# A change to a kernel

A Trainium2 kernel in raw Bass. Each change is traced through the code before it is run; then its result is given, and at the end why.

## The inputs

From the reference program:

~~~python
D_MODEL = 1024
BATCH = 1
SEQ = 512
DEPTH = 1
RET_HEADS = 4
RET_DK = 128
RET_DV = 256
RET_CHUNK = 128
DIFF_HEADS = 4
DIFF_DK = 128
DIFF_DV = 256
Q_BLOCK = 128
ROPE_THETA = 10000.0
N_GROUPS = 4
EXPERTS_PER_GROUP = 8
N_EXPERTS = 32
TOP_K = 2
D_EXPERT = 512
MOE_BLOCK = 128
EPS = 1e-6
RET_QK = 512
RET_V = 1024
DIFF_QK = 1024
DIFF_V = 1024
IN_OFFSETS = (512, 1024, 2048, 3072, 4096, 5120, 6144, 7168)
D_IN = 8192
CHUNK = 64
D_MIX = D_MODEL
ATTN_HEADS = 8
ATTN_KV_HEADS = 2
HEAD_DIM = 64
ATTN_GROUP = ATTN_HEADS // ATTN_KV_HEADS
WINDOW = 128
WIN_CHUNKS = WINDOW // CHUNK
BAND = (WIN_CHUNKS + 1) * CHUNK
D_ATTN = ATTN_HEADS * HEAD_DIM
D_KV = ATTN_KV_HEADS * HEAD_DIM
POOL_WINDOWS = (2, 4, 8, 16)
POOL_GROUPS = len(POOL_WINDOWS)
D_POOL = D_MIX - D_ATTN
POOL_GROUP_DIM = D_POOL // POOL_GROUPS
D_IN_2 = D_ATTN + 2 * D_KV + D_POOL
REL_BUCKETS = 32
REL_MAX_DIST = 128
PEER_KEYS = 128
PEER_EXPERTS = PEER_KEYS * PEER_KEYS
PEER_HEADS = 8
PEER_TOPK = 16
def setup_inputs(seed=0):
    out = dict(first_inputs(seed))
    for name, value in second_inputs(seed + 1).items():
        if name != "x":
            out[name + "_2"] = value
    return out
def setup_inputs(seed=0):
    import zlib
    import numpy as np
    out = dict(_drawn_inputs(seed))
    spreads = {}
    factors = {'lam_q1': 3.571,
     'lam_k1': 4.196,
     'lam_q2': 3.612,
     'lam_k2': 2.946,
     'diff_norm': 4.716,
     'b_router_group': 16.313,
     'b_router_expert': 4.253,
     'norm_final': 2.711,
     'norm1_g_2': 4.753,
     'q_norm_g_2': 8.0,
     'k_norm_g_2': 8.0,
     'attn_sinks_2': 8.0,
     'pool_scale_2': 14.675,
     'norm2_g_2': 64.0,
     'rel_bias_2': 4.399}
    for name, (base, spread) in spreads.items():
        noise = np.random.default_rng([zlib.crc32(name.encode()), seed]).standard_normal(out[name].shape)
        drawn = base * np.exp(spread * noise) if base else spread * noise
        out[name] = __import__('jax').numpy.asarray(drawn.astype(out[name].dtype))
    for name, factor in factors.items():
        out[name] = (out[name] * factor).astype(out[name].dtype)
    return out
~~~

## The kernel

This version passes the check below. Parts that the changes do not touch are left out, as marked.

~~~python
from contextlib import ExitStack
import concourse.bass as bass
from concourse import mybir
F32 = mybir.dt.float32
F32R = mybir.dt.float32r
I32 = mybir.dt.int32
U32 = mybir.dt.uint32
ACT = mybir.ActivationFunctionType
ALU = mybir.AluOpType
AX = mybir.AxisListType
P = 128
T = 512
TT = T // P
D = 1024
DC = D // P
# ... lines 16 to 20 left out
SLAB = 4096
# ... lines 22 to 34 left out
DENSE = T - P
GATE_TOKENS = 32
# ... lines 37 to 40 left out
S_MOE = 22
# ... lines 42 to 51 left out
        self.sem, self.n = sem, 0
# ... lines 53 to 76 left out
        for half in range(2):
# ... lines 78 to 85 left out
        src = m.weights[s] if isinstance(s, int) else m.weights[bass.ds(s, 1)].rearrange("a p n -> (a p) n")
# ... lines 87 to 116 left out
    def _(sp):
        load_halves(m, sp, first + 2, min(last + 3, S_MOE))
    @block.gpsimd
    def _(pool):
        for s in range(first + 1, min(last + 2, S_MOE)):
            pool_low(m, pool, s, 0)
def three_passes(pe, out, w, x, start, stop):
    pe.matmul(out, w[0], x[0], start=start, stop=False)
    pe.matmul(out, w[0], x[1], start=False, stop=False)
    return pe.matmul(out, w[1], x[0], start=False, stop=stop)
# ... lines 127 to 148 left out
def split_acts(m, act, dve, source, high, low, counts, ahead=0):
# ... lines 150 to 159 left out
        block = own.enter_context(nc.Block(no_gpsimd_drain=True))
        first, last = jobs[0][0], jobs[-1][0]
        @block.sync
        def _(sp):
            for s in range(first + 2, min(last + 3, S_WQ)):
                load_halves(m, sp, s, s + 1)
        @block.gpsimd
        def _(pool):
            for s in range(first + 1, min(last + 2, S_WQ)):
                pool_low(m, pool, s, s % 2)
        @block.tensor
        def _(pe):
            if source is not None:
                pe.wait_ge(acts_low, DC)
            for s, acts, _, _, _ in jobs:
                pe_features(m, pe, s, acts)
        @block.scalar
        def _(act):
            if source is not None:
                for k in range(DC):
                    act.activation(jobs[0][1][0][:, k, :], source[:, k, :], ACT.Copy).then_inc(acts_high, 1)
            for s in range(first, min(last + 1, S_WQ - 1)):
                for j in range(4):
                    act_high(m, act, s + 1, j, (s + 1) % 2)
# ... lines 184 to 203 left out
        sb = lambda name, shape, dt=F32: own.enter_context(nc.sbuf_tensor(name, shape, dt))
# ... lines 205 to 233 left out
        block = own.enter_context(nc.Block(no_gpsimd_drain=True))
        d = m.dram
        loads = [(c_row[:, :], d.c.to_broadcast([P, D])), (b_ada[:, :], d.b_ada),
                 (pos[:, :], d.positions.to_broadcast([P, T])), (m.const[:, :], d.const),
                 (m.vec[:, :, :], d.vec), (m.dn[:, :], d.diff_norm), (m.small[:, :], d.small),
                 (m.sinks[:, :], d.sinks.to_broadcast([P, SWA_HEADS])), (rel[:, :], d.rel_bias),
                 (buckets[:, :], d.buckets)]
        loads += [(lam_in[:, i, :], a.to_broadcast([P, P])) for i, a in enumerate(d.lams)]
        @block.sync
        def _(sp):
            for s in range(4):
                if s >= 3:
                    sp.wait_ge(m.ada_used, s - 2)
                sp.dma_start(ada[:, s % 3, :], d.w_ada[s]).then_inc(ada_loaded[s % 3], 16)
            sp.dma_start(m.xT[:, :, :], d.x).then_inc(xin, 16)
            sp.wait_ge(xin, 16)
# ... lines 250 to 271 left out
        def _(pe):
            pe.wait_ge(wide_ready, 1)
            pe.wait_ge(small, 16 * len(loads))
            for h in range(SWA_HEADS):
                if h >= 4:
                    pe.wait_ge(dist_sb, h - 3)
                pe.matmul(m.bank[h % 4][:, 0:VEC], rel_wide[:, h, :], buckets[:, :],
                          start=True, stop=True).then_inc(dist_mm, 1)
# ... lines 280 to 318 left out
    chain = lambda instruction: m.chain(dve, instruction)
# ... lines 320 to 322 left out
def stage_norm(nc, m, name, src, dst, scale, work=None):
    work = dst if work is None else work
    squares, total, root, scaled = m.norm_sems
# ... lines 326 to 328 left out
        rstd = own.enter_context(nc.sbuf_tensor(name + "_rstd", [P, T], F32))
        block = own.enter_context(nc.Block(no_gpsimd_drain=True))
        @block.scalar
        def _(act):
            for k in range(DC):
                act.activation(work[:, k, :], src[:, k, :], ACT.Square).then_inc(squares, 1)
            act.wait_ge(total, n + 1)
            act.activation(rstd[:, :], m.bank[4][:, :], ACT.Sqrt, bias=m.eps[:, :], scale=1.0 / D).then_inc(root, 1)
        @block.tensor
        def _(pe):
            for k in range(DC):
                pe.wait_ge(squares, n * DC + k + 1)
                mm = pe.matmul(m.bank[4][:, :], m.ones, work[:, k, :], start=(k == 0), stop=(k == DC - 1))
            mm.then_inc(total, 1)
        @block.vector
        def _(dve):
            dve.wait_ge(root, n + 1)
            m.chain(dve, dve.reciprocal(rstd[:, :], rstd[:, :]))
            for k in range(DC):
                dve.scalar_tensor_tensor(out=dst[:, k, :], in0=src[:, k, :], scalar=scale[:, k:k + 1],
                                         in1=rstd[:, :], op0=ALU.mult, op1=ALU.mult).then_inc(scaled, 1)
def stage_norm_split(nc, m, name, src, dst, scale, shift=None, first=None):
    squares, total, root, scaled = m.norm_sems
    n = m.norms
    m.norms += 1
    high, low = dst
    with ExitStack() as own:
        rstd = own.enter_context(nc.sbuf_tensor(name + "_rstd", [P, T], F32))
        work = own.enter_context(nc.sbuf_tensor(name + "_work", [P, DC, T], F32))
        rounded = m.sem(name + "_rounded")
        block = own.enter_context(nc.Block(no_gpsimd_drain=True))
        @block.sync
        def _(sp):
            if first is not None:
                load_halves(m, sp, first, first + 2)
        @block.gpsimd
        def _(pool):
            if first is not None:
                pool_low(m, pool, first, 0)
# ... lines 368 to 384 left out
        def _(pe):
            for k in range(DC):
                pe.wait_ge(squares, n * DC + k + 1)
                mm = pe.matmul(m.bank[4][:, :], m.ones, work[:, k, :], start=(k == 0), stop=(k == DC - 1))
            mm.then_inc(total, 1)
# ... lines 390 to 408 left out
        block = own.enter_context(nc.Block(no_gpsimd_drain=True))
        half = P // 2
        split_ahead(m, nc, block, rotated[0][0], values[-1][0])
        @block.tensor
        def _(pe):
            for s, _, _ in rotated:
                pe_features(m, pe, s, acts)
            for s, _ in values:
                pe_tokens(m, pe, s, acts)
        @block.vector
        def _(dve):
            chain = lambda instruction: m.chain(dve, instruction)
            for s, dst, chunk in rotated:
                for j in range(4):
                    m.wait_product(dve, s, j)
                    acc = m.bank[j]
                    dve.tensor_tensor(straight[:, :], acc[:, :], m.rot_cos[:, :], ALU.mult)
                    dve.tensor_tensor(crossed[0:half, :], acc[half:P, :], m.rot_sin[half:P, :], ALU.mult)
                    chain(dve.tensor_tensor(crossed[half:P, :], acc[0:half, :], m.rot_sin[0:half, :], ALU.mult))
                    chain(dve.tensor_tensor(dst[:, chunk + j, :], straight[:, :], crossed[:, :], ALU.add))
                    dve.sem_inc(m.emptied, 1)
        @block.scalar
        def _(act):
            for s, _, _ in rotated:
                for j in range(4):
                    act_high(m, act, s + 1, j, 0)
            m.wait_emptied(act, 4 * len(rotated))
            for s, column in values:
                for j in range(4):
                    act_high(m, act, s + 1, j, 0)
                m.wait_product(act, s, 3)
                for j in range(TT):
                    act.activation(vals[:, j, column:column + 512], m.bank[j][:, :], ACT.Copy).then_inc(m.emptied, 1)
# ... lines 442 to 454 left out
        sb = lambda name, shape: own.enter_context(nc.sbuf_tensor(name, shape, F32))
# ... lines 456 to 462 left out
        block = own.enter_context(nc.Block(no_gpsimd_drain=True))
# ... lines 464 to 467 left out
        def _(sp):
            sp.dma_start(decay[:, :, :], m.dram.decay).then_inc(s.decay, 16)
            sp.wait_ge(s.decay, 16)
# ... lines 471 to 497 left out
        def _(act):
            for h in range(HEADS):
                head_norm_act(m, act, o_banks[h % 2], ss_bank, squares, std, h, s)
# ... lines 501 to 522 left out
    gates = {"times_silu": ACT.Silu, "sigmoid": ACT.Sigmoid}
# ... lines 524 to 528 left out
        block = own.enter_context(nc.Block(no_gpsimd_drain=True))
        tiles = [(job, j) for job in jobs for j in range(4)]
        h0 = m.act_splits
        first, last = jobs[0][0], jobs[-1][0]
# ... lines 533 to 553 left out
        def _(pool):
            for s in range(first + 1, min(last + 2, S_MOE)):
                pool_low(m, pool, s, 0)
        @block.tensor
        def _(pe):
            for s, acts, needed, _, _, _ in jobs:
                if needed:
                    pe.wait_ge(low_count, h0 + needed)
                pe_features(m, pe, s, acts)
# ... lines 563 to 638 left out
        sb = lambda name, shape: own.enter_context(nc.sbuf_tensor(name, shape, F32))
# ... lines 640 to 648 left out
        block = own.enter_context(nc.Block(no_gpsimd_drain=True))
# ... lines 650 to 775 left out
def stage_route(nc, m, xT, hT, scale, shift):
    E = EXPERTS
    squares, total, root, scaled = m.norm_sems
    norm = m.norms
    m.norms += 1
    with ExitStack() as own:
        sb = lambda name, shape, dt=F32: own.enter_context(nc.sbuf_tensor("rt_" + name, shape, dt))
        rstd = sb("rstd", [P, T])
# ... lines 784 to 809 left out
        pair_f, second_f = sb("pair_f", [P, BLOCKS]), sb("second_f", [P, BLOCKS])
# ... lines 811 to 819 stand in the diff
        iota = m.const[:, C_IOTA:C_IOTA + P]
        flat = lambda tile: tile[:, :, :].rearrange("p k t -> p (k t)")
        @block.sync
        def _(sp):
            sp.dma_start(w_r[:, :, :], d.w_router).then_inc(loads, 16)
            sp.dma_start(b_r[:, :], d.b_router.to_broadcast([P, 36])).then_inc(loads, 16)
            load_first_expert(m, sp)
# ... lines 827 to 834 stand in the diff
                if t >= 1:
                    pe.wait_ge(rows_ready, 2 * t)
# ... lines 837 to 871 left out
        def _(act):
            for k in range(DC):
                act.activation(hT[:, k, :], xT[:, k, :], ACT.Square).then_inc(squares, 1)
            act.wait_ge(total, norm + 1)
            act.activation(rstd[:, :], m.bank[4][:, :], ACT.Sqrt, bias=m.eps[:, :], scale=1.0 / D).then_inc(root, 1)
# ... lines 877 to 882 stand in the diff
                for i in range(2):
                    act.wait_ge(turned, 2 * t + i + 1)
                    act.activation(rows[:, t % 2, i * 512:(i + 1) * 512], m.bank[5 + i][:, :], ACT.Copy).then_inc(rows_ready, 1)
            act.wait_ge(gx_ready, 1)
            act.activation(gexp[:, :, :], gexp[:, :, :], ACT.Exp).then_inc(gx_done, 1)
            act.activation(m.pair_w[:, 1, :], m.pair_w[:, 1, :], ACT.Exp).then_inc(gx_done, 1)
        @block.vector
        def _(dve):
# ... lines 891 to 938 left out
            src = over[:, :]
            a = 0
            step = 1
            while step < E:
                dve.tensor_copy(scan[:, a, 0:step], src[:, 0:step])
                chain(dve.tensor_tensor(scan[:, a, step:E], src[:, step:E], src[:, 0:E - step], ALU.add))
                src = scan[:, a, :]
# ... lines 946 to 969 left out
            dve.sem_inc(placed, 1)
# ... lines 971 to 974 left out
            dve.wait_ge(table, 1)
# ... lines 976 to 981 stand in the diff
            chain(dve.tensor_scalar(m.pair_w[:, 0, :], m.pair_w[:, 1, :], 1.0, None, ALU.add))
# ... lines 983 to 985 left out
def stage_experts(nc, m):
    F = 512
    E = EXPERTS
    COUNT = 3 * E
# ... lines 990 to 996 stand in the diff
        hid = sb("hid", [P, F])
# ... lines 998 to 1005 stand in the diff
        block = own.enter_context(nc.Block(no_gpsimd_drain=True))
# ... lines 1007 to 1023 left out
        def slabs_before(p):
            return 4 * (S_MOE + p)
        @block.sync
        def _(sp):
            for p in range(2, COUNT):
                for h in range(2):
                    if p >= 3:
                        sp.wait_ge(m.lows, slabs_before(p - 3) + 2 * h + 2)
                    sp.dma_start(raw(p, h), m.weights[slab_at[p]][:, h * half:(h + 1) * half]).then_inc(m.moe_loaded[p % 3][h], 16)
            e = sp.value_load(m.steer[0:1, 0:1], min_val=0, max_val=EXPERTS - 1)
            for i in range(2):
                sp.wait_ge(m.lows, slabs_before(COUNT + i - 3) + 4)
                sp.dma_start(m.over_w[i], m.weights[bass.ds(e * 3 + (S_MOE + i), 1)].rearrange("a p n -> (a p) n")
                             ).then_inc(m.over_gu[0], 16)
        @block.gpsimd
        def _(pool):
            def gather(i, where, sem):
                pool.indirect_dma_start(
                    out=where, out_offset=None, in_=d.h_rows,
                    in_offset=bass.IndirectOffsetOnAxis(ap=m.tokens[:, i:i + 1], axis=0),
                    bounds_check=T - 1, oob_is_err=False).then_inc(sem, 16)
            def store(i):
                pool.wait_ge(y_sb, 2 * i + 2)
# ... lines 1047 to 1056 stand in the diff
            for i in range(2):
                gather(E + i, m.over_x[:, i, :], m.over_x_in[i])
# ... lines 1059 to 1064 left out
        def _(pe):
# ... lines 1066 to 1079 left out
            def into_hidden(i, p, bank, h):
                pe.wait_ge(m.lows, slabs_before(p) + 2 * h + 2)
                for k in range(4 * h, 4 * h + 4):
                    at, cols = slice(k * P, (k + 1) * P), slice(k * F, (k + 1) * F)
# ... lines 1084 to 1098 left out
            def down(i):
# ... lines 1100 to 1103 left out
                for k in range(4):
                    if k % 2 == 0:
                        pe.wait_ge(m.lows, slabs_before(p) + k + 2)
                    for n in range(2):
                        at, cols = slice(k * P, (k + 1) * P), slice(k * D + n * F, k * D + (n + 1) * F)
# ... lines 1109 to 1126 left out
        def _(act):
            def highs(p):
                if p >= 2:
                    act.wait_ge(m.products, slabs_before(p - 1))
                for h in range(2):
                    wait_raw(act, p, h)
                    act.activation(m.high[:, p % 2, h * half:(h + 1) * half], raw(p, h), ACT.Copy).then_inc(m.highs, 2)
            def turned(i):
# ... lines 1135 to 1144 left out
            def hidden(i):
                act.wait_ge(hidt_mm, i + 1)
                if i >= 1:
                    act.wait_ge(m.products, slabs_before(at_down(i - 1) + 1))
                act.activation(hid_high[:, :], m.bank[6][:, :], ACT.Copy).then_inc(hidt_high, 1)
            def out(i):
                if i >= 2:
                    act.wait_ge(y_out[i % 2], 16 * (i // 2))
                act.wait_ge(m.products, slabs_before(at_down(i) + 1))
# ... lines 1154 to 1160 stand in the diff
            for i in range(E):
                if i + 1 < E:
                    highs(at_gate(i + 1))
# ... lines 1164 to 1174 left out
        def _(dve):
            def low(p, h):
                part = slice(h * half, (h + 1) * half)
                dve.wait_ge(m.highs, slabs_before(p) + 2 * h + 2)
                dve.tensor_tensor(m.low[:, p % 2, part], raw(p, h), m.high[:, p % 2, part].bitcast(F32),
                                  ALU.subtract).then_inc(m.lows, 2)
            def turned(i):
# ... lines 1182 to 1186 left out
            def hidden(i):
                dve.wait_ge(gated, i + 1)
                dve.wait_ge(m.products, slabs_before(at_up(i) + 1))
                if i >= 1:
                    dve.wait_ge(hidt_mm, i)
                dve.tensor_tensor(hid[:, :], gate[:, :], m.bank[1][:, :], ALU.mult).then_inc(hid_ready, 1)
# ... lines 1193 to 1206 stand in the diff
                if i + 1 < E:
                    low(at_gate(i + 1), 0)
                    low(at_gate(i + 1), 1)
                hidden(i)
                low(at_down(i), 0)
# ... lines 1212 to 1218 left out
def stage_combine(nc, m, xT):
    with ExitStack() as own:
        rows = own.enter_context(nc.sbuf_tensor("cmb_rows", [P, 2, 2, D], F32))
        arrived = [m.sem(f"cmb_in{i}") for i in range(2)]
        mixed, turned, added = (m.sem(f"cmb_{v}") for v in ("mixed", "turned", "added"))
        block = own.enter_context(nc.Block(no_gpsimd_drain=True))
        @block.sync
        def _(sp):
            for t in range(TT):
                if t >= 2:
                    sp.wait_ge(turned, 2 * (t - 1))
                for k in range(2):
                    first = k * T + t * P
                    sp.dma_start(rows[:, t % 2, k, :], m.dram.y_rows[first:first + P, :]).then_inc(arrived[t % 2], 16)
# ... lines 1233 to 1252 left out
        def _(pe):
            for t in range(TT):
                pe.wait_ge(mixed, t + 1)
                if t >= 2:
                    pe.wait_ge(added, DC * (t - 1))
                for k in range(DC):
                    mm = pe.transpose(m.bank[2 * (t % 2) + k // 4][:, (k % 4) * P:(k % 4 + 1) * P],
                                      rows[:, t % 2, 0, k * P:(k + 1) * P], m.ident)
                    if k % 4 == 3:
                        mm.then_inc(turned, 1)
# ... lines 1263 to 1265 left out
        sb = lambda name, shape: own.enter_context(nc.sbuf_tensor("in2_" + name, shape, F32))
# ... lines 1267 to 1271 left out
        block = own.enter_context(nc.Block(no_gpsimd_drain=True))
        heads = [(S_IN2, j) for j in range(4)] + [(S_IN2 + 2, 0)]
        @block.sync
        def _(sp):
            load_halves(m, sp, S_IN2 + 2, S_IN2 + 5)
        @block.gpsimd
        def _(pool):
            for s in range(S_IN2 + 1, S_IN2 + 4):
                pool_low(m, pool, s, s % 2)
# ... lines 1281 to 1357 left out
def stage_window(nc, m, qT, kT, vals, d_pool, cat):
    with ExitStack() as own:
        sb = lambda name, shape: own.enter_context(nc.sbuf_tensor("swa_" + name, shape, F32))
# ... lines 1361 to 1368 left out
        loads, scores, shifted, exped, probs, turned, turned_sb, out_ready, out_sb, sinks_e, pooled, scored = (
            m.sem(f"swa_{v}") for v in ("loads", "scores", "shifted", "exped", "probs", "turned", "turned_sb", "out",
                                        "out_sb", "sinks", "pooled", "scored"))
        block = own.enter_context(nc.Block(no_gpsimd_drain=True))
        d = m.dram
        @block.sync
        def _(sp):
            for h in range(H):
                sp.dma_start(bias[:, h, :], d.bias_band[h]).then_inc(loads, 16)
            sp.dma_start(pool_w[:, :, :], d.pool_w).then_inc(loads, 16)
            sp.wait_ge(loads, 16 * (H + 1))
# ... lines 1380 to 1425 left out
        def _(act):
# ... lines 1427 to 1434 left out
            for u, (t, half) in enumerate(units):
                if u + 1 < len(units):
                    exponents(u + 1)
                first = first_key(t) // P
# ... lines 1439 to 1487 left out
def stage_peer(nc, m, h, xT):
    H, K, N = PH, TOPK, PK
    RING, ROWS_AHEAD = 4, 5
# ... lines 1491 to 1497 stand in the diff
    ADD_AT = 4
    QUADS = GATE_TOKENS // 4
    high_in, low_in = h
    d = m.dram
    iota = m.const[:, C_IOTA:C_IOTA + P]
    squares, total, root, scaled = m.norm_sems
# ... lines 1504 to 1511 left out
    with ExitStack() as own:
        sb = lambda name, shape, dt=F32: own.enter_context(nc.sbuf_tensor("pe_" + name, shape, dt))
        raw = sb("raw", [P, RING, D])
        high = sb("high", [P, RING, D], F32R)
        low = sb("low", [P, RING, D], F32R)
        with ExitStack() as part:
            pb = lambda name, shape, dt=F32: part.enter_context(nc.sbuf_tensor("pe_" + name, shape, dt))
            work, rstd = pb("work", [P, DC, T]), pb("rstd", [P, T])
        with ExitStack() as part:
            pb = lambda name, shape, dt=F32: part.enter_context(nc.sbuf_tensor("pe_" + name, shape, dt))
            sc = pb("sc", [P, TT, 2 * H, N])
        with ExitStack() as part:
            pb = lambda name, shape, dt=F32: part.enter_context(nc.sbuf_tensor("pe_" + name, shape, dt))
            gt = pb("gt", [P, 2, DENSE // GATE_TOKENS, 8, GATE_TOKENS])
            coef = pb("coef", [P, 4, DENSE])
        table = sb("table", [P, 2, N, GATE_TOKENS])
# ... lines 1528 to 1537 left out
        rows = sb("rows", [P, ROWS_AHEAD, D])
        with ExitStack() as part:
            pb = lambda name, shape, dt=F32: part.enter_context(nc.sbuf_tensor("pe_" + name, shape, dt))
# ... lines 1541 to 1550 left out
        row_gate, row_act, row_coef = sb("row_gate", [P, N]), sb("row_act", [P, N]), sb("row_coef", [P, N])
        e_turned = sb("e_turned", [P, 3, DENSE])
        gl = sb("gl", [P, 2, 4, DENSE])
# ... lines 1554 to 1557 left out
        (highs, lows_pool, lows_dve, done, bank_free, rounded, h_lows, keys_in, q_ready, scored, score_sb, ranked, placed,
         exp_ready, exp_done, turned, turned_sb, row_mm, row_sb, hot_ready, gated, gates_mm, gates_sb, dots, acted,
         weighed, adds, summed, coef_ready, coef_highs, coef_lows, out_ready, stored) = (
            m.sem(f"pe_{x}") for x in (
                "highs", "lows_pool", "lows_dve", "done", "bank_free", "rounded", "h_lows", "keys_in", "q_ready", "scored",
                "score_sb", "ranked", "placed", "exp_ready", "exp_done", "turned", "turned_sb", "row_mm", "row_sb",
                "hot_ready", "gated", "gates_mm", "gates_sb", "dots", "acted", "weighed", "adds", "summed", "coef_ready",
                "coef_highs", "coef_lows", "out_ready", "stored"))
        done_out = m.sem("pe_done_out")
# ... lines 1567 to 1572 stand in the diff
            else:
                engine.wait_ge(lows_dve, g + 1 - BY_POOL)
        @block.sync
        def _(sp):
            for g in range(CHUNKS):
                if g >= RING:
                    wait_low(sp, g - RING)
# ... lines 1580 to 1586 stand in the diff
            for k in range(DC):
                sp.wait_ge(done_out, k + 1)
                sp.dma_start(d.out[:, k, :], xT[:, k, :]).then_inc(stored, 16)
            sp.wait_ge(stored, 16 * DC)
        @block.gpsimd
        def _(pool):
# ... lines 1593 to 1597 left out
            for r in range(2 * N):
# ... lines 1599 to 1605 left out
                pool.indirect_dma_start(
                    out=rows[:, r % ROWS_AHEAD, :], out_offset=None, in_=d.u_rows if r < N else d.v_rows,
                    in_offset=bass.IndirectOffsetOnAxis(ap=place[:, k:k + 1], axis=0)).then_inc(row_in[r % ROWS_AHEAD], 16)
        @block.tensor
        def _(pe):
            def features(g, first, width):
                slot = g % RING
                wait_low(pe, g)
                if g >= 3:
                    pe.wait_ge(bank_free, g - 2)
                for k in range(DC):
                    at = slice(k * P, (k + 1) * P)
                    mm = three_passes(pe, m.bank[g % 3][:, 0:width], [high[:, slot, at], low[:, slot, at]],
                                      [high_in[:, k, first:T], low_in[:, k, first:T]], k == 0, k == DC - 1)
                mm.then_inc(done, 1)
# ... lines 1621 to 1635 left out
            def gates(b):
# ... lines 1637 to 1644 left out
                    mm.then_inc(gates_mm, 1)
            for k in range(DC):
# ... lines 1647 to 1655 stand in the diff
                        pe.matmul(out, high_in[:, k, 0:P].bitcast(F32), m.ident, start=True, stop=False)
                        mm = pe.matmul(out, low_in[:, k, 0:P].bitcast(F32), m.ident, start=False, stop=True)
# ... lines 1658 to 1662 left out
            for u in range(N):
                features(U0 + u, P, DENSE)
# ... lines 1665 to 1676 stand in the diff
                slot = g % RING
# ... lines 1678 to 1685 stand in the diff
                        mm.then_inc(out_ready, 1)
                if v < N - 1:
                    mm.then_inc(done, 1)
# ... lines 1689 to 1693 left out
        def _(act):
# ... lines 1695 to 1709 left out
            def table_out_of(b):
                for quad in (2 * b, 2 * b + 1):
                    block_of, at = quad // QUADS, quad % QUADS
                    if at == 0 and block_of >= 2:
                        act.wait_ge(table_out[block_of % 2], 16 * (block_of // 2))
                    act.wait_ge(gates_mm, quad + 1)
                    act.activation(table[:, block_of % 2, :, 4 * at:4 * at + 4].rearrange("p e c -> p c e"),
                                   m.bank[3 + quad % 4][:, :].rearrange("p (c e) -> p c e", e=N), ACT.Copy).then_inc(gates_sb, 1)
# ... lines 1718 to 1733 stand in the diff
                    act.wait_ge(done, V0 + 4 * (n - 1))
                act.activation(coef_high[n % 2], coef[:, :, :], ACT.Copy).then_inc(coef_highs, 1)
            for k in range(DC):
                act.activation(work[:, k, :], xT[:, k, :], ACT.Square).then_inc(squares, 1)
# ... lines 1738 to 1757 left out
            for u in range(N):
                g, n, j = U0 + u, u // 4, u % 4
                act.wait_ge(done, g + 1)
                if j == 0 and n >= 2:
# ... lines 1762 to 1778 stand in the diff
                while mult < BATCHES and batch_at(mult) + 1 <= u:
                    gate_batch(mult)
                    mult += 1
# ... lines 1782 to 1795 stand in the diff
                    coef_round(n + 1)
                if n + 3 < N // 4:
                    bring(n + 3)
                for j in range(4):
                    if V0 + 4 * n + j + RING < CHUNKS:
                        split(V0 + 4 * n + j + RING)
        @block.vector
        def _(dve):
# ... lines 1804 to 1879 left out
            def hots(b):
# ... lines 1881 to 1886 left out
                for i in range(2):
                    last = dve.tensor_tensor(hot[:, b % 2, i, :, :], bcast(iota, 1, HOT),
# ... lines 1889 to 1895 left out
            def add_row(k):
# ... lines 1897 to 1901 left out
                else:
                    dve.wait_ge(adds, k - 1)
                    dve.scalar_tensor_tensor(out=sums[:, k % 2, :], in0=rows[:, slot, :], scalar=row_coef[:, k:k + 1],
                                             in1=sums[:, k % 2, :], op0=ALU.mult, op1=ALU.add).then_inc(adds, 1)
            def product(n):
# ... lines 1907 to 1913 stand in the diff
            def coef_rest(n):
                dve.wait_ge(coef_highs, n + 1)
                dve.tensor_tensor(coef_low[n % 2], coef[:, :, :], coef_high[n % 2].bitcast(F32), ALU.subtract
# ... lines 1917 to 1928 stand in the diff
            dve.wait_ge(row_sb, 1)
# ... lines 1930 to 1949 stand in the diff
                    take(V0 + v + 3)
# ... lines 1951 to 1961 left out
def stage_overflow(nc, m):
    F = 512
    with ExitStack() as own:
        sb = lambda name, shape, dt=F32: own.enter_context(nc.sbuf_tensor("ov_" + name, shape, dt))
        xT = sb("xT", [P, D])
# ... lines 1967 to 1972 left out
        x, x_in, gu_in = m.over_x, m.over_x_in, m.over_gu
        down_in = [m.sem(f"ov_down{i}") for i in range(2)]
        xt_mm, xt_sb, gu, gated, hid_ready, hidt_mm, hidt_sb, y_mm, y_sb, y_out = (
            m.sem(f"ov_{v}") for v in ("xt_mm", "xt_sb", "gu", "gated", "hid", "hidt_mm", "hidt_sb", "y_mm", "y_sb", "y_out"))
        block = own.enter_context(nc.Block(no_gpsimd_drain=True))
# ... lines 1978 to 2079 left out
def program(nc, d):
    with ExitStack() as ctx:
# ... lines 2082 to 2085 left out
        m.sem = lambda name: nc.alloc_semaphore(name=name)
        keep = lambda name, shape, dt=F32: ctx.enter_context(nc.sbuf_tensor(name, shape, dt))
        m.psum = ctx.enter_context(nc.psum_tensor("psum", [P, 8, 512], F32))
        m.bank = [m.psum[:, i, :] for i in range(8)]
        m.tile_final, m.finals = held("tile_final"), 0
        m.acts_high, m.acts_low, m.act_splits = held("acts_high"), held("acts_low"), 0
        m.half_loaded = [held(f"half_loaded{i}") for i in range(4)]
        m.highs, m.lows = held("slab_highs"), held("slab_lows")
        m.products = held("products")
        m.chain = Chain(held("vector_order"))
        m.emptied, m.emptied_after = held("banks_emptied"), 0
        m.gate_ready, m.gate_used, m.gates = held("gate_ready"), held("gate_used"), 0
# ... lines 2098 to 2103 left out
        m.before = m.const[:, C_BEFORE:C_BEFORE + P]
        m.vec = keep("vec", [P, 5, DC])
# ... lines 2106 to 2114 left out
        m.tokens = keep("tokens", [P, BLOCKS], I32)
# ... lines 2116 to 2118 left out
        m.xT = keep("xT", [P, DC, T])
        xT = m.xT
        before_stages = nc.snapshot_sems()
        with ExitStack() as first:
# ... lines 2123 to 2152 left out
            with ExitStack() as parts:
                do = [parts.enter_context(nc.sbuf_tensor(name, [P, DC, T], F32R)) for name in ("do_high", "do_low")]
                other = parts.enter_context(nc.sbuf_tensor("diff_gate", [P, DC, T], F32))
                stage_linear(nc, m, "mix_out", [
# ... lines 2157 to 2159 left out
                    (S_OUT, h, 2 * DC, "add_scaled", (xT, 0, m.mod[:, 16:24]), None),
                    (S_OUT + 1, h, 2 * DC, "add_scaled", (xT, 4, m.mod[:, 16:24]), None)], source=(roT, do[0], do[1]))
        block_one = ctx.enter_context(ExitStack())
# ... lines 2163 to 2175 stand in the diff
        block_one.close()
# ... lines 2177 to 2179 left out
        with ExitStack() as second:
# ... lines 2181 to 2186 left out
            with ExitStack() as attention:
# ... lines 2188 to 2190 left out
                with ExitStack() as pool:
                    poolT = pool.enter_context(nc.sbuf_tensor("pooled", [P, 4, T], F32))
# ... lines 2193 to 2290 left out
    d.h_rows = scratch("h_rows", (T, D))
    d.y_rows = scratch("y_rows", (2 * T, D))
    d.gelu = scratch("gelu_rows", (PK // 4, P, 4, DENSE))
    d.gates = scratch("gates_rows", (DENSE // GATE_TOKENS, P, PK, GATE_TOKENS))
# ... lines 2295 to 2300 left out
~~~

## The check

Each version is built for the chip and then run in the instruction-level simulator with its race detector on. The run must end, and the outputs must be finite and agree with the reference within bounds. A version can fail by a data race, a semaphore race, a deadlock, NaN or inf, wrong values, a read of memory that it has not written, or a refusal by the build. The simulator fills memory that was never written with NaN and refuses most reads of bytes that still belong to an earlier tile.

## Change 1, to the kernel above

~~~diff
--- before.py
+++ after.py
@@ -811,9 +811,9 @@
         whose = sb("whose", [P, 2, 8])
         whose_t = sb("whose_t", [P, 8, E])
         rows = sb("rows", [P, 2, D])
-        loads, shifted, lg, gx_ready, gx_done, hot_ready, ranked, placed, table, turned, rows_ready = (
+        loads, shifted, lg, gx_ready, gx_done, hot_ready, ranked, placed, table, turned, rows_ready, cleared, named = (
             m.sem(f"rt_{x}") for x in ("loads", "shifted", "lg", "gx_ready", "gx_done", "hot", "ranked", "placed", "table",
-                                       "turned", "rows"))
+                                       "turned", "rows", "cleared", "named"))
         rows_out = [m.sem(f"rt_rows_out{i}") for i in range(2)]
         block = own.enter_context(nc.Block(no_gpsimd_drain=True))
         d = m.dram
@@ -827,8 +827,24 @@
             for t in range(TT):
                 sp.wait_ge(rows_ready, 2 * (t + 1))
                 sp.dma_start(d.h_rows[t * P:(t + 1) * P, :], rows[:, t % 2, :]).then_inc(rows_out[t % 2], 16)
+        @block.gpsimd
+        def _(pool):
+            pool.memset(m.moe_x[:, :, :], 0.0).then_inc(cleared, 1)
+            pool.memset(m.over_x[:, :, :], 0.0).then_inc(cleared, 1)
+            half = SLAB // 2
+            for h in range(2):
+                pool.wait_ge(m.highs, 4 * S_MOE + 2 * h + 2)
+                pool.tensor_tensor(m.low[:, 0, h * half:(h + 1) * half], m.half_slab[:, h, :],
+                                   m.high[:, 0, h * half:(h + 1) * half].bitcast(F32), ALU.subtract).then_inc(m.lows, 2)
+            pool.wait_ge(cleared, 2)
             for i in range(2):
-                sp.wait_ge(rows_out[i], 16 * TT // 2)
+                pool.wait_ge(rows_out[i], 16 * TT // 2)
+            pool.wait_ge(named, 1)
+            for i in range(2):
+                pool.indirect_dma_start(
+                    out=m.moe_x[:, i, :], out_offset=None, in_=d.h_rows,
+                    in_offset=bass.IndirectOffsetOnAxis(ap=m.tokens[:, i:i + 1], axis=0),
+                    bounds_check=T - 1, oob_is_err=False).then_inc(m.moe_x_in[i], 16)
         @block.tensor
         def _(pe):
             def turn(t):
@@ -877,6 +893,10 @@
             for k in range(DC):
                 act.wait_ge(scaled, norm * DC + k + 1)
                 act.activation(hT[:, k, :], hT[:, k, :], ACT.Identity, bias=shift[:, k:k + 1]).then_inc(shifted, 1)
+            half = SLAB // 2
+            for h in range(2):
+                act.wait_ge(m.half_loaded[h], 16 + 16 * S_MOE)
+                act.activation(m.high[:, 0, h * half:(h + 1) * half], m.half_slab[:, h, :], ACT.Copy).then_inc(m.highs, 2)
             for t in range(TT):
                 if t >= 2:
                     act.wait_ge(rows_out[t % 2], 16 * (t // 2))
@@ -976,6 +996,7 @@
             chain(dve.tensor_scalar(pair_f[:, :], m.bank[4][:, 0:BLOCKS], float(2 * T), None, ALU.add))
             chain(dve.tensor_scalar(second_f[:, :], pair_f[:, :], float(T), float(T), ALU.is_ge, ALU.mult))
             chain(dve.tensor_tensor(m.tokens[:, :], pair_f[:, :], second_f[:, :], ALU.subtract))
+            dve.sem_inc(named, 1)
             chain(dve.tensor_copy(m.pairs[:, :], pair_f[:, :]))
             dve.wait_ge(gx_done, 2)
             chain(dve.tensor_reduce(gsum[:, :], gexp[:, :, :], AX.X, ALU.add))
@@ -990,7 +1011,7 @@
     half = SLAB // 2
     with ExitStack() as own:
         sb = lambda name, shape, dt=F32: own.enter_context(nc.sbuf_tensor("moe_" + name, shape, dt))
-        x = sb("x", [P, 2, D])
+        x, x_in = m.moe_x, m.moe_x_in
         x_high = sb("x_high", [P, 2, D], F32R)
         x_low = sb("x_low", [P, 2, D], F32R)
         gate = sb("gate", [P, F])
@@ -998,8 +1019,6 @@
         hid_high = sb("hid_high", [P, F], F32R)
         hid_low = sb("hid_low", [P, F], F32R)
         y = sb("y", [P, 2, D])
-        named = m.sem("moe_named")
-        x_in = [m.sem(f"moe_x{i}") for i in range(2)]
         y_out = [m.sem(f"moe_y{i}") for i in range(2)]
         xt_mm, xt_high, xt_low, gated, hid_ready, hidt_mm, hidt_high, hidt_low, y_sb = (
             m.sem(f"moe_{v}") for v in ("xt_mm", "xt_high", "xt_low", "gated", "hid", "hidt_mm", "hidt_high", "hidt_low", "y_sb"))
@@ -1047,10 +1066,8 @@
                 pool.indirect_dma_start(
                     out=d.y_rows, out_offset=bass.IndirectOffsetOnAxis(ap=m.pairs[:, i:i + 1], axis=0),
                     in_=y[:, i % 2, :], in_offset=None, bounds_check=2 * T - 1, oob_is_err=False).then_inc(y_out[i % 2], 16)
-            pool.wait_ge(named, 1)
-            for i in range(E):
-                if i >= 2:
-                    pool.wait_ge(xt_mm, 2 * (i - 1))
+            for i in range(2, E):
+                pool.wait_ge(xt_mm, 2 * (i - 1))
                 gather(i, x[:, i % 2, :], x_in[i % 2])
                 if i >= 3:
                     store(i - 3)
@@ -1154,7 +1171,6 @@
                 for n in range(2):
                     act.activation(y[:, i % 2, n * F:(n + 1) * F], m.bank[2 + n][:, :], ACT.Copy).then_inc(y_sb, 1)
             turned(0)
-            highs(0)
             turned(1)
             highs(1)
             silu(0)
@@ -1193,14 +1209,9 @@
             def hidden_low(i):
                 dve.wait_ge(hidt_high, i + 1)
                 dve.tensor_tensor(hid_low[:, :], m.bank[6][:, :], hid_high[:, :].bitcast(F32), ALU.subtract).then_inc(hidt_low, 1)
-            chain = lambda instruction: m.chain(dve, instruction)
-            dve.memset(x[:, :, :], 0.0)
-            chain(dve.memset(m.over_x[:, :, :], 0.0))
-            dve.sem_inc(named, 1)
             turned(0)
-            low(0, 0)
-            low(0, 1)
             turned(1)
+            dve.wait_ge(m.lows, slabs_before(1))
             low(1, 0)
             low(1, 1)
             for i in range(E):
@@ -1491,7 +1502,8 @@
     U0, V0 = 16, 16 + N
     CHUNKS = V0 + N
     BY_POOL = U0 + 40
-    RANK = 9
+    RANK, LATER = 10, 5
+    SLABS = N // 4
     HOT, BATCHES = 8, DENSE // 8
     HOT_AT = 38
     DOT_AT = 42
@@ -1567,6 +1579,8 @@
         gl_out, gl_in, gt_in, table_out = ([m.sem(f"pe_{x}{i}") for i in range(2)] for x in ("gl_out", "gl_in", "gt_in", "table_out"))
         row_in = [m.sem(f"pe_row{i}") for i in range(ROWS_AHEAD)]
         block = own.enter_context(nc.Block(no_gpsimd_drain=True))
+        def v_slab(n):
+            return (n + SLABS - 2) % SLABS
         def wait_low(engine, g):
             if g < BY_POOL:
                 engine.wait_ge(lows_pool, g + 1)
@@ -1580,7 +1594,8 @@
                 if g < V0:
                     src = m.weights[S_WQ + g // 4][:, (g % 4) * D:(g % 4 + 1) * D]
                 else:
-                    src = d.v_rows[(g - V0) * P:(g - V0 + 1) * P, :]
+                    first = 4 * v_slab((g - V0) // 4) + g % 4
+                    src = d.v_rows[first * P:(first + 1) * P, :]
                 sp.dma_start(raw[:, g % RING, :], src).then_inc(raw_in[g % RING], 16)
                 if g == RING - 1:
                     sp.dma_start(subkeys[:, :, :], d.subkeys).then_inc(keys_in, 16)
@@ -1647,9 +1662,19 @@
                 pe.wait_ge(squares, norm * DC + k + 1)
                 mm = pe.matmul(m.bank[5][:, :], m.ones, work[:, k, :], start=(k == 0), stop=(k == DC - 1))
             mm.then_inc(total, 1)
-            pe.wait_ge(h_lows, DC)
+            for g in range(3):
+                wait_low(pe, g)
+            for k in range(DC):
+                at = slice(k * P, (k + 1) * P)
+                pe.wait_ge(h_lows, k + 1)
+                for g in range(3):
+                    mm = three_passes(pe, m.bank[g][:, :], [high[:, g, at], low[:, g, at]],
+                                      [high_in[:, k, :], low_in[:, k, :]], k == 0, k == DC - 1)
+                    if k == DC - 1:
+                        mm.then_inc(done, 1)
             for g in range(U0):
-                features(g, 0, T)
+                if g >= 3:
+                    features(g, 0, T)
                 if g == 0:
                     for k in range(DC):
                         out = m.bank[6 + k // 4][:, (k % 4) * P:(k % 4 + 1) * P]
@@ -1665,12 +1690,11 @@
                 if u == 0:
                     scores(U0 - 1)
                 for t in range(1, TT):
-                    if u == RANK * (t + 1) + 2:
+                    if u == RANK * (t + 1) + LATER:
                         turn(t)
                 while batch < BATCHES and batch_at(batch) + 2 <= u:
                     gates(batch)
                     batch += 1
-            pe.wait_ge(bank_free, V0)
             pe.wait_ge(gates_sb, 2 * BATCHES)
             for v in range(N):
                 g, n, j = V0 + v, v // 4, v % 4
@@ -1678,8 +1702,10 @@
                 wait_low(pe, g)
                 if j == 0:
                     pe.wait_ge(coef_lows, n + 1)
-                for k in range(DC):
+                for k in (3, 4, 5, 6, 7, 0, 1, 2) if v == 0 else range(DC):
                     at = slice(k * P, (k + 1) * P)
+                    if v == 0 and k == 0:
+                        pe.wait_ge(bank_free, V0)
                     mm = three_passes(pe, m.bank[k][:, P:T], [high[:, slot, at], low[:, slot, at]],
                                       [coef_high[n % 2][:, j, :], coef_low[n % 2][:, j, :]], v == 0, v == N - 1)
                     if v == N - 1:
@@ -1718,16 +1744,17 @@
                     if at == QUADS - 1:
                         act.wait_ge(gates_sb, quad + 1)
                         act.dma_start(d.gates[block_of], table[:, block_of % 2, :, :]).then_inc(table_out[block_of % 2], 16)
+            def bring_gates(n):
+                pair, first = n // 2, 4 * v_slab(n)
+                if pair >= 2:
+                    act.wait_ge(coef_ready, 2 * pair - 2)
+                act.dma_start(gt[:, pair % 2, :, :, :], d.gates[:, :, first:first + 8, :].rearrange("b p e t -> p b e t")
+                              ).then_inc(gt_in[pair % 2], 16)
             def bring(n):
-                if n >= 2:
-                    act.wait_ge(coef_ready, n - 1)
-                act.dma_start(gl[:, n % 2, :, :], d.gelu[n]).then_inc(gl_in[n % 2], 16)
+                act.wait_ge(coef_ready, n - 1)
+                act.dma_start(gl[:, n % 2, :, :], d.gelu[v_slab(n)]).then_inc(gl_in[n % 2], 16)
                 if n % 2 == 0:
-                    pair = n // 2
-                    if pair >= 2:
-                        act.wait_ge(coef_ready, 2 * pair - 2)
-                    act.dma_start(gt[:, pair % 2, :, :, :], d.gates[:, :, 4 * n:4 * n + 8, :].rearrange("b p e t -> p b e t")
-                                  ).then_inc(gt_in[pair % 2], 16)
+                    bring_gates(n)
             def coef_round(n):
                 act.wait_ge(coef_ready, n + 1)
                 if n >= 2:
@@ -1762,17 +1789,23 @@
                     act.wait_ge(gl_out[n % 2], 16 * (n // 2))
                 act.activation(gl[:, n % 2, j, :], m.bank[g % 3][:, 0:DENSE], ACT.Gelu).then_inc(bank_free, 1)
                 split(g + RING)
-                if j == 3:
+                if j == 3 and n < SLABS - 2:
                     act.wait_ge(bank_free, g + 1)
                     act.dma_start(d.gelu[n], gl[:, n % 2, :, :]).then_inc(gl_out[n % 2], 16)
+                if u == N - 12:
+                    for i in range(2):
+                        act.wait_ge(table_out[i], 16 * (DENSE // GATE_TOKENS) // 2)
+                    bring_gates(0)
+                if u == N - 2:
+                    coef_round(0)
                 if u == 0:
                     score_out(U0 - 1)
                 for t in range(TT):
-                    if u == RANK * t + 6:
+                    if u == RANK * t + 7:
                         act.wait_ge(exp_ready, t + 1)
                         act.activation(best[:, :, :], best[:, :, :], ACT.Exp).then_inc(exp_done, 1)
                 for t in range(1, TT):
-                    if u == RANK * (t + 1) + 2:
+                    if u == RANK * (t + 1) + LATER:
                         act.wait_ge(turned, t)
                         act.activation(e_turned[:, :, (t - 1) * P:t * P], m.bank[7][:, 0:3 * P].rearrange("p (i q) -> p i q", q=P),
                                        ACT.Copy).then_inc(turned_sb, 1)
@@ -1782,14 +1815,10 @@
                 while out < BATCHES and batch_at(out) + 2 <= u:
                     table_out_of(out)
                     out += 1
-            for i in range(2):
-                act.wait_ge(gl_out[i], 16 * N // 8)
-                act.wait_ge(table_out[i], 16 * (DENSE // GATE_TOKENS) // 2)
-            bring(0)
-            bring(1)
             act.wait_ge(dots, N)
             act.activation(row_act[:, :], row_act[:, :], ACT.Gelu).then_inc(acted, 1)
-            coef_round(0)
+            for i in range(2):
+                act.wait_ge(gl_out[i], 16 * (SLABS - 2) // 2)
             bring(2)
             for n in range(N // 4):
                 if n + 1 < N // 4:
@@ -1907,7 +1936,10 @@
                 tokens = lambda ap: ap.rearrange("p c (b t) -> p c b t", t=GATE_TOKENS)
                 if n >= 1:
                     dve.wait_ge(coef_lows, n)
-                dve.wait_ge(gl_in[n % 2], 16 * (n // 2 + 1))
+                if n < 2:
+                    dve.wait_ge(bank_free, V0 - 4 + 4 * n)
+                else:
+                    dve.wait_ge(gl_in[n % 2], 16 * (n // 2))
                 dve.wait_ge(gt_in[n // 2 % 2], 16 * (n // 4 + 1))
                 half = gt[:, n // 2 % 2, :, 4 * (n % 2):4 * (n % 2) + 4, :].rearrange("p b c t -> p c b t")
                 dve.tensor_tensor(tokens(coef[:, :, :]), tokens(gl[:, n % 2, :, :]), half, ALU.mult).then_inc(coef_ready, 1)
@@ -1917,12 +1949,14 @@
                                   ).then_inc(coef_lows, 1)
             dve.wait_ge(root, norm + 1)
             chain(dve.reciprocal(rstd[:, :], rstd[:, :]))
-            for k in range(DC):
-                dve.scalar_tensor_tensor(out=work[:, k, :], in0=xT[:, k, :], scalar=m.vec[:, 4, k:k + 1],
-                                         in1=rstd[:, :], op0=ALU.mult, op1=ALU.mult).then_inc(scaled, 1)
-            for k in range(DC):
-                dve.wait_ge(rounded, k + 1)
-                dve.tensor_tensor(low_in[:, k, :], work[:, k, :], high_in[:, k, :].bitcast(F32), ALU.subtract).then_inc(h_lows, 1)
+            for k in range(DC + 2):
+                if k < DC:
+                    dve.scalar_tensor_tensor(out=work[:, k, :], in0=xT[:, k, :], scalar=m.vec[:, 4, k:k + 1],
+                                             in1=rstd[:, :], op0=ALU.mult, op1=ALU.mult).then_inc(scaled, 1)
+                if k >= 2:
+                    dve.wait_ge(rounded, k - 1)
+                    dve.tensor_tensor(low_in[:, k - 2, :], work[:, k - 2, :], high_in[:, k - 2, :].bitcast(F32),
+                                      ALU.subtract).then_inc(h_lows, 1)
             for n in range(2 * H):
                 first_rank(n)
             batch = row = 0
@@ -1930,20 +1964,23 @@
             for u in range(N):
                 if U0 + u + 3 >= BY_POOL:
                     take(U0 + u + 3)
-                if u < RANK * TT:
+                if u < RANK * TT and u % RANK < 9:
                     second_rank(u // RANK, u % RANK)
                 while batch < BATCHES and batch_at(batch) <= u:
                     hots(batch)
                     batch += 1
+                if u == N - 3:
+                    product(0)
+                if u == N - 1:
+                    coef_rest(0)
                 while row < dots_by(u):
                     dot(row)
                     row += 1
-            product(0)
-            coef_rest(0)
-            dve.wait_ge(acted, 1)
-            chain(dve.tensor_tensor(row_coef[:, :], row_act[:, :], row_gate[:, :], ALU.mult))
             row = 0
             for v in range(N):
+                if v == ADD_AT:
+                    dve.wait_ge(acted, 1)
+                    chain(dve.tensor_tensor(row_coef[:, :], row_act[:, :], row_gate[:, :], ALU.mult))
                 if v % 4 == 0 and v // 4 + 1 < N // 4:
                     product(v // 4 + 1)
                 if V0 + v + 3 < CHUNKS:
@@ -2163,13 +2200,17 @@
         m.half_slab = block_one.enter_context(nc.sbuf_tensor("half_slab_moe", [P, 4, SLAB // 2], F32))
         m.high, m.low = (block_one.enter_context(nc.sbuf_tensor(name, [P, 2, SLAB], F32R)) for name in ("slab_high_moe", "slab_low_moe"))
         hT = block_one.enter_context(nc.sbuf_tensor("hT", [P, DC, T], F32))
+        m.over_x = block_one.enter_context(nc.sbuf_tensor("over_x", [P, 2, D], F32))
+        tokens_of = block_one.enter_context(ExitStack())
+        m.moe_x = tokens_of.enter_context(nc.sbuf_tensor("moe_x", [P, 2, D], F32))
+        m.moe_x_in = [m.sem(f"moe_x{i}") for i in range(2)]
         stage_route(nc, m, xT, hT, m.scale[:, 1, :], m.mod[:, 24:32])
-        m.over_x = block_one.enter_context(nc.sbuf_tensor("over_x", [P, 2, D], F32))
         m.spare_slab = hT[:, :, :].rearrange("p c t -> p (c t)")
         m.over_w = [m.half_slab[:, 2 * i:2 * i + 2, :].rearrange("p a n -> p (a n)") for i in range(2)]
         m.moe_loaded = [[m.sem(f"moe_loaded{i}_{h}") for h in range(2)] for i in range(3)]
         m.over_gu, m.over_x_in = [[m.sem(f"over_{x}{i}") for i in range(2)] for x in ("gu", "x")]
         stage_experts(nc, m)
+        tokens_of.close()
         stage_overflow(nc, m)
         stage_combine(nc, m, xT)
         stage_norm(nc, m, "norm_final", xT, xT, m.vec[:, 2, :], work=hT)
~~~

### Trace

1. Hunks in order.
- stage_route: new semaphores `cleared`, `named`; the final `rows_out` waits move from `sp` to a new `pool` body, which clears `m.moe_x` and `m.over_x`, forms low slab 0 and issues gathers 0 and 1. `act` forms high slab 0; `dve` increments `named`.
- stage_experts: `x` and `x_in` come from `m`; the memsets, `highs(0)`, `low(0,*)` and the first two gathers go.
- stage_peer: `RANK` 10, `LATER` 5, `SLABS` 32, rotated `v_slab`; PE interleaves chunks 0 to 2; first V product visits banks 3..7, 0..2; `bring_gates(0)`, `product(0)`, `coef_round(0)`, `coef_rest(0)` move into the U loop; `row_coef` moves to v == 4.
- program: `over_x` and `moe_x` are allocated before route.

2. Can gather 0 meet unwritten or busy bytes? `pool.wait_ge(cleared, 2)` follows both memsets. `rows_out[i]` is awaited at 16*4//2 = 32, and each of the two semaphores gets two DMAs of 16, so all of h_rows has landed. `named` rises after `chain(...)` on `m.tokens`, so it is not raised by a sequencer instruction ahead of an unfinished write, provided Chain waits (its body is left out, and the neighbouring dependent operations rely on it). Out-of-range tokens leave zeros. This closes.

3. Do the moved waits leave `rows` reusable too early? Pool cannot leave its body before both counts reach 32, and SP has no other user of `rows`. Gathers may be in flight past the block, but they write `moe_x`, held until `tokens_of.close()`, and read `m.tokens`, held for the program. Experts starts at i = 2 with `xt_mm >= 2`, as the old loop did for i = 2; counts on `x_in` continue at 32.

4. Slab 0 counts. ACT adds 2 per half to `highs`, from 88 to 92. Pool waits 90 and 92, then adds 2 each to `lows`, giving 92. The operands are SBUF only, legal on GpSimd. ACT's wait of 16 + 16*22 = 368 fits earlier slabs adding 32 per pair plus one load; the loader is left out. In experts `dve.wait_ge(m.lows, slabs_before(1))` is 4*23 = 92, so pool's and DVE's increments of `lows` are ordered. SP's p = 3 load waits 90 and 92, which come after pool's read of the raw halves. No fault.

5. Does space grow? Route gains 16 KiB; experts loses local `x` and gains the same in `moe_x`. Route's full list is left out, so the total cannot be formed. Semaphores grow by one net. Nothing printed shows a refusal.

6. PE start in stage_peer. Chunks 0, 1, 2 accumulate in banks 0, 1, 2, one group per bank, so `first_mm` clears none of the others' bits, as the Trainium skill's PSUM page states per bank and quadrant. `h_lows >= k+1` implies `rounded`. `done` rises to 3 in chunk order, and features(3) waits `bank_free >= 1`. DVE at k = 2 waits `rounded >= 1` after `scaled` is 3; at k = 9 it waits 8. ACT needs only `scaled`. There is no cycle.

7. Is bring_gates(0) safe? The ExitStack parts close before `table` is allocated, so `table` (32 KiB) starts where `gt` does: gt slot 0 covers bytes 0 to 12287, slot 1 to 24575, coef to 30719. At u = 116 ACT waits both `table_out` at 16*12//2 = 96, all twelve table stores. That protects gt, and coef through `gt_in`. The same ACT queue must have issued every table_out_of by u = 115, so `batch_at(47) + 2 <= 115` is required; `batch_at` is left out. A step of one and a half from 38 would give 110, but this is not proved.

8. Product(0). v_slab(0) = 30 and v_slab(1) = 31; v_slab(2) = 0; v_slab(31) = 29. U slabs 30 and 31 remain in gl slots 0 and 1. DVE waits `bank_free >= 140`, set by u = 123, then 144 for product(1). Stores for slabs 0..29 give 15 each, 240, matching `16 * (SLABS - 2) // 2`. bring(2) waits `coef_ready >= 1` before overwriting slot 0; bring(3) waits 2. Product(2) waits `gl_in[0] >= 16`, product(4) 32. Gates for pair 0 read experts 120..127, pair 1 reads 0..7, the last 112..119. V rows use the same slab map and `g % 4`, since V0 = 144.

9. Does the end of the U loop deadlock? DVE at u = 125 takes 144, whose high ACT split at u = 124, then product(0) needs ACT u = 123 and the gates DMA. ACT at u = 126 waits `coef_ready >= 1`, then DVE at u = 127 waits `coef_highs >= 1`. Each points backwards. coef_high and coef_low live in declarations left out; if they overlaid a buffer still read at u = 127 there would be a race, but no printed line shows it.

10. PE V start. `gates_sb >= 96` frees banks 3 to 6; ACT's read of bank 7 for the turns comes earlier on that in-order queue. Banks 0 to 2 wait `bank_free >= 144` at k = 0. `done` attaches to the last matmul, k = 2, and the TensorE page says matmuls complete in program order.

11. Ranking. Steps 0..8 run at u = 10t..10t+8, exponent at 10t+7, turns at 25, 35, 45. Could hots at u = 38 need the turn at 45? Batch 0 covers tokens of the first dense tile, turned at 25; batch 32 needs the third. A demand for all three turns at 38 would lock, since ACT u = 45 needs DVE lows of chunk 61 taken at u = 42; the wait is left out, and per-tile use is the natural reading. At t = 3 DVE's take(57) needs a split that ACT issues before its exponent wait at u = 37.

12. row_coef at v = 4: ACT raises `acted` after `dots >= N`, before bring(2), and DVE waits it before product(2). Nothing waits in a circle.

13. Forecast: a pass. The riskiest access is the early gates load over `table`, closed by the two `table_out` waits at 96. The remaining risk sits in `batch_at`, the hots wait, the coefficient overlays and route space.

Verdict before the run: it passes the check (chance of passing: 76 in 100).

### Result

The version passed the check. It also gave the right result on a Trainium2 chip.

## Why change 1 passed

A near version failed with a semaphore race:

~~~text
SemaphoreRace: DVE (I-9904) increments semaphore 108:slab_lows from 92 to 94 and is not ordered after SP (I-5153)'s wait for it >= 92, which can be met by Pool (I-4798) (incremented it to 92) and also by this update: on hardware the wait may pass after either.
~~~

From that version to this one:

~~~diff
--- before.py
+++ after.py
@@ -1212,4 +1212,5 @@
             turned(0)
             turned(1)
+            dve.wait_ge(m.lows, slabs_before(1))
             low(1, 0)
             low(1, 1)
~~~

Slab 0's low half-slabs are now made by `pool.tensor_tensor(...)`, while DVE makes slab 1's. Both raise `m.lows`: Pool from 88 to 90 and 92, DVE from 92 onward. SP reloads the raw halves of slab 0 on `slabs_before(p - 3) + 2 * h + 2`, which is 90 and 92 for p = 3.

Without `dve.wait_ge(m.lows, slabs_before(1))`, `low(1, 0)` waits only for `m.highs` at 94, which ACT supplies without Pool's second low. `turned(0)` and `turned(1)` follow the gathers, but Pool issues those with no wait for its own subtractions' completion. DVE's +2 could therefore stand in for Pool's second +2, and SP could refill a half that Pool still reads.

The near run's message says this: DVE's increment from 92 to 94 can also meet SP's wait for 92. That SP wait is likely the p = 3, h = 1 reload.

The added wait asks for 4*(22+1) = 92, reachable only by Pool's two increments, so every DVE increment follows both. The deciding rule, that a wait must not be one that another increment, not ordered after the wait, can meet in place of one it counts, comes from the message; the counts come from the code. In the old code DVE made both slabs' lows in its own order, so this pairing did not exist.

The trace in hindsight. The forecast was right. Step 4 decided it: it found the wait for 92 and said that it orders the increments of Pool and DVE. It did not show that `m.highs` and the gathers fail to give that order, and step 13 named the `table` overlay as riskiest instead. Steps 2, 4, 5, 6, 7, 9 and 11 leaned partly on left-out lines: the body of Chain, the half loader, route's space, the `rounded` producer, `batch_at`, the coefficient declarations and the wait in `hots`. The 110 in step 7 was a guess at a slope. The pass settles those doubts for the checker as to space, deadlock and the overlays; the chip run shows a right result there.

To carry over. When the earlier part of a stream of counted increments moves to another engine and a third engine waits for less than the stream's total, check that the first increment left on the old engine waits for the moved ones' completion or comes after the third engine's wait that counts them, since that engine's threshold may otherwise be met by the wrong increment.
